# A change to a kernel

A Trainium2 kernel in Tile. Each change is traced through the code before it is run; then its result is given, and at the end why.

## The inputs

From the reference program:

~~~python
D_MODEL = 1024
BATCH = 1
SEQ = 512
DEPTH = 1
DEC_BATCH = 8
DEC_SEQ = 4
PAST_LEN = 4096
PAGE_SIZE = 128
PLE_DIM = 256
D_FF = 2816
EPS = 1e-6
SSD_HEADS = 16
SSD_HEADDIM = 64
SSD_DINNER = SSD_HEADS * SSD_HEADDIM
SSD_STATE = 128
SSD_GROUPS = 2
CONV_W = 4
SSD_CHUNK = 128
CONV_DIM = SSD_DINNER + 2 * SSD_GROUPS * SSD_STATE
HG_HEADS = 8
HG_DK = 128
HG_DV = 128
HG_WIDTH = HG_HEADS * HG_DV
HG_CHUNK = 16
D_MIX = SSD_DINNER + HG_WIDTH
D_IN_PROJ = SSD_DINNER + CONV_DIM + SSD_HEADS + 2 * HG_HEADS * HG_DK + 2 * HG_WIDTH
kernel_name = "hymba_ssd_hgrn2_macaron_step"
_drawn_inputs = setup_inputs
def setup_inputs(seed: int = 0) -> dict:
    key = jax.random.key(seed)
    ks = iter(jax.random.split(key, 40))
    f32 = jnp.float32
    nrm = lambda shape, s: jax.random.normal(next(ks), shape, f32) * s
    gain = lambda shape: 1.0 + nrm(shape, 0.02)
    dt0 = jnp.exp(jax.random.uniform(next(ks), (DEPTH, SSD_HEADS), f32, np.log(1e-3), np.log(1e-1)))
    return {
        "x_prompt": nrm((BATCH, SEQ, D_MODEL), 1.0),
        "x_sample": nrm((DEC_BATCH, DEC_SEQ, D_MODEL), 1.0),
        "state_conv": nrm((DEPTH, DEC_BATCH, CONV_W - 1, CONV_DIM), 1.0),
        "state_ssm": nrm((DEPTH, DEC_BATCH, SSD_HEADS, SSD_HEADDIM, SSD_STATE), 0.1),
        "state_hgrn": nrm((DEPTH, DEC_BATCH, HG_HEADS, HG_DK, HG_DV), 0.3),
        "p_prompt": nrm((DEPTH, BATCH, SEQ, PLE_DIM), 1.0),
        "p_sample": nrm((DEPTH, DEC_BATCH, DEC_SEQ, PLE_DIM), 1.0),
        "norm_ffn1": gain((DEPTH, D_MODEL)),
        "w_ffn1_up": nrm((DEPTH, D_MODEL, 2 * D_FF), D_MODEL ** -0.5),
        "w_ffn1_down": nrm((DEPTH, D_FF, D_MODEL), D_FF ** -0.5),
        "norm_mix": gain((DEPTH, D_MODEL)),
        "w_in": nrm((DEPTH, D_MODEL, D_IN_PROJ), D_MODEL ** -0.5),
        "conv_w": nrm((DEPTH, CONV_W, CONV_DIM), CONV_W ** -0.5),
        "conv_b": nrm((DEPTH, CONV_DIM), 0.02),
        "dt_bias": dt0 + jnp.log(-jnp.expm1(-dt0)),
        "a_log": jnp.log(jax.random.uniform(next(ks), (DEPTH, SSD_HEADS), f32, 1.0, 16.0)),
        "d_skip": gain((DEPTH, SSD_HEADS)),
        "ssd_norm": gain((DEPTH, SSD_DINNER)),
        "hg_lb_logits": nrm((DEPTH + 1, HG_HEADS * HG_DK), 0.1),
        "hg_norm": gain((DEPTH, HG_WIDTH)),
        "w_out": nrm((DEPTH, D_MIX, D_MODEL), D_MIX ** -0.5),
        "norm_ffn2": gain((DEPTH, D_MODEL)),
        "w_ffn2_up": nrm((DEPTH, D_MODEL, 2 * D_FF), D_MODEL ** -0.5),
        "w_ffn2_down": nrm((DEPTH, D_FF, D_MODEL), D_FF ** -0.5),
        "norm_ple": gain((DEPTH, D_MODEL)),
        "w_ple_gate": nrm((DEPTH, D_MODEL, D_MODEL), D_MODEL ** -0.5),
        "w_ple_proj": nrm((DEPTH, PLE_DIM, D_MODEL), PLE_DIM ** -0.5),
        "ple_post_norm": gain((DEPTH, D_MODEL)),
        "norm_final": gain((D_MODEL,)),
    }
def setup_inputs(seed=0):
    import zlib
    import numpy as np
    out = dict(_drawn_inputs(seed))
    spreads = {}
    factors = {'norm_ffn1': 4.821,
     'd_skip': 38.844,
     'ssd_norm': 28.65,
     'hg_norm': 46.838,
     'norm_ffn2': 8.0,
     'norm_ple': 64.0,
     'ple_post_norm': 64.0,
     'norm_final': 7.473}
    for name, (base, spread) in spreads.items():
        noise = np.random.default_rng([zlib.crc32(name.encode()), seed]).standard_normal(out[name].shape)
        drawn = base * np.exp(spread * noise) if base else spread * noise
        out[name] = __import__('jax').numpy.asarray(drawn.astype(out[name].dtype))
    for name, factor in factors.items():
        out[name] = (out[name] * factor).astype(out[name].dtype)
    return out
~~~

## The kernel

This version passes the check below. Parts that the changes do not touch are left out, as marked.

~~~python
from contextlib import ExitStack
import numpy as np
import concourse.bass as bass
import concourse.tile as tile
from concourse import mybir
from concourse._compat import with_exitstack
F32 = mybir.dt.float32
F32R = mybir.dt.float32r
AF = mybir.ActivationFunctionType
ALU = mybir.AluOpType
PSUM = bass.MemoryType.PSUM
DRAM = bass.MemoryType.DRAM
P = 128
T = 544
TP = 512
TS_ = 32
HN = 272
NB = 8
KD = 8
NFF = 22
NH = 8
EPS = 1e-6
VEC = {}
# ... lines 24 to 29 left out
NVEC = _o
CST = {}
# ... lines 32 to 36 left out
NCST = _o
@with_exitstack
def body(ctx, tc, xT, pT, hconv, hssm, hhg, vecs, csts, scanm, w1u, w1d, w_in, w_dt, w_o, w2u, w2d, w_pg, w_pp,
         y_o, conv_o, ssmp_o, hgp_o, ssms_o, hgs_o):
    nc = tc.nc
    V, A, G, PE = nc.vector, nc.scalar, nc.gpsimd, nc.tensor
    def tt(out, a, b, op, eng=None):
        (eng or V).tensor_tensor(out=out, in0=a, in1=b, op=op)
    def stt(out, a, s, b, op0, op1):
        V.scalar_tensor_tensor(out=out, in0=a, scalar=s, in1=b, op0=op0, op1=op1)
    def ts(out, a, s1, op0, s2=None, op1=None, eng=None):
        if s2 is None:
            (eng or V).tensor_scalar(out=out, in0=a, scalar1=s1, scalar2=None, op0=op0)
        else:
            (eng or V).tensor_scalar(out=out, in0=a, scalar1=s1, scalar2=s2, op0=op0, op1=op1)
    def act(out, in_, f, scale=1.0, bias=0.0):
        A.activation(out=out, in_=in_, func=f, scale=scale, bias=bias)
    def f32(t):
        return t.bitcast(F32)
    const = ctx.enter_context(tc.tile_pool(name="const", bufs=1))
    xwp = ctx.enter_context(tc.tile_pool(name="xwp", bufs=1))
    wp = ctx.enter_context(tc.tile_pool(name="wp", bufs=3))
    dram = ctx.enter_context(tc.tile_pool(name="dram", bufs=1, space=DRAM))
    cst = const.tile([P, NCST], F32, name="cst")
    vec = const.tile([P, NVEC], F32, name="vec")
    ones = const.tile([P, P], F32, name="ones")
    epsc = const.tile([P, 1], F32, name="epsc")
    nc.sync.dma_start(vec, vecs)
    G.memset(ones, 1.0)
    G.memset(epsc, EPS)
    def vc(name, i):
        o = VEC[name][0] + i
        return vec[:, o:o + 1]
    def vs(name, a=0, b=None):
        o, w = VEC[name]
        return vec[:, o + a:o + (w if b is None else b)]
    def cs(name):
        o, w = CST[name]
        return cst[:, o:o + w]
    big = ctx.enter_context(tc.tile_pool(name="big", bufs=2, space=PSUM))
    sm = ctx.enter_context(tc.tile_pool(name="sm", bufs=4, space=PSUM))
    def small():
        return sm.tile([P, 512], F32, name="ps_s", tag="s")
    def slab(src, n=KD):
        raw = wp.tile([P, 8, P], F32, name="wraw", tag="wraw")
        hi = wp.tile([P, 8, P], F32R, name="whi", tag="whi")
        lo = wp.tile([P, 8, P], F32R, name="wlo", tag="wlo")
        nc.sync.dma_start(raw[:, :n], src)
        A.copy(hi[:, :n], raw[:, :n])
        tt(lo[:, :n], raw[:, :n], f32(hi[:, :n]), ALU.subtract)
        return hi, lo
    def mm6(ps, whi, wlo, xhi, xlo, start, stop, m=P):
        seq = ((whi, xhi), (whi, xlo), (wlo, xhi))
        for n, (w, x) in enumerate(seq):
            for hf in range(2):
                PE.matmul(ps[:m, hf, :HN], w, x[:, hf * HN:(hf + 1) * HN], start=start and n == 0,
                          stop=stop and n == 2)
    def h2(t):
        return t.rearrange("p (a b) -> p a b", a=2)
    def new_xw(tag):
        return xwp.tile([P, T], F32R, name=tag, tag="xw", bufs=16)
    def split(src, scale):
        hi = new_xw("xwh")
        lo = new_xw("xwl")
        act(hi, src, AF.Copy, scale=scale)
        stt(lo, src, scale, f32(hi), ALU.mult, ALU.subtract)
        return hi, lo
    def inv_rms(out, srcs, n):
        for hf in range(2):
            sl = slice(hf * HN, (hf + 1) * HN)
            ps = small()
            for i, src in enumerate(srcs):
                PE.matmul(ps[:, :HN], ones, src[:, sl], start=i == 0, stop=i == len(srcs) - 1)
            act(out[:, sl], ps[:, :HN], AF.Sqrt, scale=1.0 / n, bias=epsc)
        V.reciprocal(out, out)
    def rms_prep(xs, nname, sqp):
        xw = []
        acc = None
        for k in range(KD):
            xw.append(split(xs[k], vc(nname, k)))
            sq = sqp.tile([P, T], F32, name="sq", tag="sq" if k else "sqa", bufs=2 if k else 1)
            act(sq, xs[k], AF.Square)
            if acc is None:
                acc = sq
            else:
                tt(acc, acc, sq, ALU.add, eng=G if k < 6 else V)
        return xw, acc
    def rms_r(acc):
        r = xwp.tile([P, T], F32, name="r", tag="r", bufs=2)
        inv_rms(r, [acc], 1024)
        return r
    def ffn(xs, nname, wu, wd, fp):
# ... lines 129 to 131 left out
        for j in range(NFF):
            pss = []
            for q in range(2):
                hi, lo = slab(wu[2 * j + q])
                ps = big.tile([P, 2, 512], F32, name="ps_up", tag="big")
# ... lines 137 to 140 left out
                t = fp.tile([P, T], F32, name="ft", tag="ft", bufs=4)
# ... lines 142 to 146 left out
            hh = fp.tile([P, T], F32R, name="hh", tag="h", bufs=44)
            hl = fp.tile([P, T], F32R, name="hl", tag="h", bufs=44)
# ... lines 149 to 151 left out
        for m in range(KD):
            ps = big.tile([P, 2, 512], F32, name="ps_dn", tag="big")
# ... lines 154 to 160 left out
    x_sp = dram.tile([KD, P, T], F32, name="x_sp")
    acs_d = dram.tile([5, 16, P], F32, name="acs_d")
    with tc.tile_pool(name="f1", bufs=1, reuse_waits="tile") as fp:
        xs = []
        for k in range(KD):
            t = fp.tile([P, T], F32, name=f"x{k}")
            nc.scalar.dma_start(t, xT[k])
            xs.append(t)
        nc.sync.dma_start(cst, csts)
        ffn(xs, "n_f1", w1u, w1d, fp)
        for k in range(KD):
            nc.scalar.dma_start(x_sp[k], xs[k])
        xw, acc = rms_prep(xs, "n_mix", fp)
        r = rms_r(acc)
    with tc.tile_pool(name="ma", bufs=28, reuse_waits="tile") as ap:
        def ring(nm, dt=F32):
            return ap.tile([P, T], dt, name=nm, tag="a")
        def proj(src):
            hi, lo = slab(src)
            ps = big.tile([P, 2, 512], F32, name="ps_in", tag="big")
            for k in range(KD):
                mm6(ps, hi[:, k], lo[:, k], xw[k][0], xw[k][1], k == 0, k == KD - 1)
            return ps
        cT = [ring(f"cT{m}") for m in range(12)]
        zs = [ring(f"zs{m}") for m in range(8)]
        with tc.tile_pool(name="ssd", bufs=1, reuse_waits="tile") as sp:
            hist = sp.tile([P, 12, 24], F32, name="hist")
            nc.scalar.dma_start(hist, hconv)
            ncv = sp.tile([P, 12, 27], F32, name="ncv")
            SO = 3 + TP
            for m in range(12):
                ps = proj(w_in[m])
                cin = sp.tile([P, SO + 7 * NB], F32, name="cin", bufs=2)
# ... lines 194 to 202 left out
                L = SO + 7 * NB - 3
                ca = sp.tile([P, SO + 7 * NB], F32, name="ca", bufs=2)
# ... lines 205 to 211 left out
            draw = sp.tile([P, KD, 16], F32, name="draw")
            dhi = sp.tile([P, KD, 16], F32R, name="dhi")
            dlo = sp.tile([P, KD, 16], F32R, name="dlo")
# ... lines 215 to 217 left out
            ps = big.tile([P, 2, 512], F32, name="ps_dt", tag="big")
            for k in range(KD):
                mm6(ps, dhi[:, k], dlo[:, k], xw[k][0], xw[k][1], k == 0, k == KD - 1, m=16)
            dtf = sp.tile([16, T], F32, name="dtf")
# ... lines 222 to 226 left out
            dx = sp.tile([P, 80], F32, name="dx")
            G.memset(dx[:, 64:80], 0.0)
            tt(dx[:, :64], pt[:, :64], vs("dtb", 0, 64), ALU.add)
            tt(dx[:TS_, 64:80], pt[:TS_, 64:80], vs("dtb", 64, 80)[:TS_], ALU.add)
            d1 = sp.tile([P, 80], F32, name="d1")
            d2 = sp.tile([P, 80], F32, name="d2")
            dq = sp.tile([P, 80], F32, name="dq")
            dt_ = sp.tile([P, 80], F32, name="dt_")
            stt(d1, dx, -1.0, dx, ALU.mult, ALU.min)
            act(d1, d1, AF.Exp)
            ts(d2, d1, 2.0, ALU.add)
            V.reciprocal(d2, d2)
            tt(d1, d1, d2, ALU.mult)
            tt(d2, d1, d1, ALU.mult)
            ts(dq, d2, 1.0 / 19, ALU.mult)
            for n in range(17, 1, -2):
                stt(dq, dq, 1.0 / n, d2, ALU.add, ALU.mult)
            stt(dq, dq, 1.0, d1, ALU.add, ALU.mult)
            ts(dq, dq, 2.0, ALU.mult)
            stt(dt_, dx, 0.0, dq, ALU.max, ALU.add)
            av = sp.tile([P, 80], F32, name="av")
            act(av, vs("alog"), AF.Exp)
            da = sp.tile([P, 80], F32, name="da")
            stt(da, av, -1.0, dt_, ALU.mult, ALU.mult)
            pa = small()
            PE.matmul(pa[:, 0:64], cs("triu"), da[:, 0:64], start=True, stop=True)
            PE.matmul(pa[:TS_, 64:80], cs("btri")[:TS_], da[:TS_, 64:80], start=True, stop=True)
            PE.matmul(pa[:, 80:144], cs("stril"), da[:, 0:64], start=True, stop=True)
            PE.matmul(pa[:TS_, 144:160], cs("bstril")[:TS_], da[:TS_, 64:80], start=True, stop=True)
            PE.matmul(pa[:, 160:224], ones, da[:, 0:64], start=True, stop=True)
            dam = sp.tile([TS_, NB, 16], F32, name="dam")
            tt(dam, da[:TS_, 64:80].unsqueeze(1).to_broadcast([TS_, NB, 16]),
               cs("bmask")[:TS_].unsqueeze(2).to_broadcast([TS_, NB, 16]), ALU.mult)
            PE.matmul(pa[:, 224:352], ones[:TS_], dam.rearrange("p a b -> p (a b)"), start=True, stop=True)
            acs = sp.tile([P, 80], F32, name="acs")
            V.tensor_copy(acs[:, :64], pa[:, :64])
            V.tensor_copy(acs[:TS_, 64:80], pa[:TS_, 64:80])
            din = sp.tile([P, 80], F32, name="din")
            act(din[:, :64], pa[:, :64], AF.Exp)
            act(din[:TS_, 64:80], pa[:TS_, 64:80], AF.Exp)
            dend = sp.tile([P, 80], F32, name="dend")
            act(dend[:, :64], pa[:, 80:144], AF.Exp)
            act(dend[:TS_, 64:80], pa[:TS_, 144:160], AF.Exp)
            cdk = sp.tile([P, 192], F32, name="cdk")
            act(cdk, pa[:, 160:352], AF.Exp)
            pr = small()
            prs = small()
            for c in range(4):
                PE.matmul(pr[:16, c * P:(c + 1) * P], da[:, 16 * c:16 * c + 16], cs("triu"), start=True, stop=True)
            PE.matmul(prs[:16, :TS_], da[:TS_, 64:80], cs("btri")[:TS_], start=True, stop=True)
            acr = sp.tile([16, T], F32, name="acr")
            V.tensor_copy(acr[:, :TP], pr[:16])
            V.tensor_copy(acr[:, TP:], prs[:16, :TS_])
            nc.sync.dma_start(acs_d[0:4].rearrange("c h t -> h c t"), acr[:, :TP].rearrange("p (c t) -> p c t", t=P))
            nc.sync.dma_start(acs_d[4][:, :TS_], acr[:, TP:])
            St = [None, None]
            def bc3(t, o, n, w, rows=P):
                return t[:rows, o:o + n].unsqueeze(2).to_broadcast([rows, n, w])
            def ssd_chunk(c, g):
                smpl = c == 4
                n = TS_ if smpl else P
                tsl = slice(c * P, c * P + n)
                co = 16 * c + 8 * g
                Bt = cT[8 + g]
                Ct = cT[10 + g]
                tri = cs("btri")[:TS_] if smpl else cs("triu")
                E = sp.tile([P, 8, P], F32, name="E", bufs=2)
                src = acs_d[c, 8 * g:8 * g + 8, :n]
                nc.sync.dma_start(E[:n, :, :n], src.partition_broadcast(n))
                for h in range(8):
                    ts(E[:n, h, :n], E[:n, h, :n], acs[:n, co + h:co + h + 1], ALU.subtract, 0.0, ALU.min)
                act(E[:n, :, :n], E[:n, :, :n], AF.Exp)
                pc = small()
                PE.matmul(pc[:n, :n], Bt[:, tsl], Ct[:, tsl], start=True, stop=True)
                cb = sp.tile([P, P], F32, name="cb", bufs=2)
                tt(cb[:n, :n], pc[:n, :n], tri, ALU.mult)
                tt(E[:n, :, :n], E[:n, :, :n], cb[:n, :n].unsqueeze(1).to_broadcast([n, 8, n]), ALU.mult)
                px = small()
                for q in range(4):
                    PE.transpose(px[:n, q * P:(q + 1) * P], cT[4 * g + q][:, tsl], cs("ident"))
                xdt = sp.tile([P, 8, 64], F32, name="xdt", bufs=2)
                xde = sp.tile([P, 8, 64], F32, name="xde", bufs=2)
                tt(xdt[:n], px[:n].rearrange("p (h q) -> p h q", q=64), bc3(dt_, co, 8, 64, n), ALU.mult)
                tt(xde[:n], xdt[:n], bc3(dend, co, 8, 64, n), ALU.mult)
                pb = small()
                PE.transpose(pb[:n, :P], Bt[:, tsl], cs("ident"))
                Bk = sp.tile([P, P], F32, name="Bk", bufs=2)
                A.copy(Bk[:n], pb[:n, :P])
                yk = sp.tile([P, 8, 64], F32, name="yk", bufs=2)
                pi = None
                if smpl:
                    Cm = sp.tile([P, NB, TS_], F32, name="Cm", bufs=2)
                    tt(Cm, Ct[:, tsl].unsqueeze(1).to_broadcast([P, NB, TS_]),
                       cs("bcol").rearrange("p (a b) -> p a b", b=TS_), ALU.mult)
                    Bm = sp.tile([TS_, NB, P], F32, name="Bm", tag="E", bufs=2)
                    tt(Bm, Bk[:n].unsqueeze(1).to_broadcast([n, NB, P]),
                       cs("bmask")[:n].unsqueeze(2).to_broadcast([n, NB, P]), ALU.mult)
                    pi = small()
                    for b in range(NB):
                        h0 = sp.tile([P, 512], F32, name="h0", bufs=2)
                        nc.sync.dma_start(h0, hssm[g, b])
                        PE.matmul(pi[:n], Cm[:, b], h0, start=b == 0, stop=b == NB - 1)
                        pu = small()
                        PE.matmul(pu, Bm[:, b], xde[:n].rearrange("p h q -> p (h q)"), start=True, stop=True)
                        hn = sp.tile([P, 8, 64], F32, name="hn", bufs=2)
                        tt(hn, h0.rearrange("p (h q) -> p h q", q=64), bc3(cdk, 64 + 16 * b + 8 * g, 8, 64), ALU.mult)
                        tt(hn, hn, pu.rearrange("p (h q) -> p h q", q=64), ALU.add)
                        nc.sync.dma_start(ssms_o[g, b], hn.rearrange("p h q -> p (h q)"))
                else:
                    pst = small()
                    PE.matmul(pst, Bk, xde.rearrange("p h q -> p (h q)"), start=True, stop=True)
                    So = St[g]
                    if So is not None:
                        pi = small()
                        PE.matmul(pi, Ct[:, tsl], So.rearrange("p h q -> p (h q)"), start=True, stop=True)
                    Sn = sp.tile([P, 8, 64], F32, name=f"S{g}", bufs=2)
                    p3 = pst.rearrange("p (h q) -> p h q", q=64)
                    if So is None:
                        V.tensor_copy(Sn, p3)
                    else:
                        tt(Sn, So, bc3(cdk, co, 8, 64), ALU.mult)
                        tt(Sn, Sn, p3, ALU.add)
                    St[g] = Sn
                    if c == 3:
                        nc.sync.dma_start(ssmp_o[g], Sn.rearrange("p h q -> p (h q)"))
                pn = small()
                for h in range(8):
                    PE.matmul(pn[:n, 64 * h:64 * h + 64], E[:n, h, :n], xdt[:n, h], start=True, stop=True)
                pn3 = pn[:n].rearrange("p (h q) -> p h q", q=64)
                if pi is None:
                    A.copy(yk[:n], pn3)
                else:
                    tt(yk[:n], pi[:n].rearrange("p (h q) -> p h q", q=64), bc3(din, co, 8, 64, n), ALU.mult)
                    tt(yk[:n], yk[:n], pn3, ALU.add)
                py = small()
                yf = yk.rearrange("p h q -> p (h q)")
                for q in range(4):
                    PE.transpose(py[:, q * P:q * P + n], yf[:n, q * P:(q + 1) * P], cs("ident")[:n, :n])
                    stt(cT[4 * g + q][:, tsl], cT[4 * g + q][:, tsl], vc("d_skip", 4 * g + q), py[:, q * P:q * P + n],
                        ALU.mult, ALU.add)
            for c in range(5):
                for g in range(2):
                    ssd_chunk(c, g)
            for m in range(8):
                ps = proj(w_in[12 + m])
                tt(h2(zs[m]), ps[:, :, :HN], h2(r), ALU.mult)
                act(zs[m], zs[m], AF.Silu)
            for g in range(2):
                sqs = []
                for q in range(4):
                    m = 4 * g + q
                    tt(cT[m], cT[m], zs[m], ALU.mult)
                    sq = sp.tile([P, T], F32, name="ysq", tag="ysq", bufs=3)
                    act(sq, cT[m], AF.Square)
                    if q:
                        tt(sqs[0], sqs[0], sq, ALU.add, eng=G if q < 3 else V)
                    else:
                        sqs.append(sq)
                rg = sp.tile([P, T], F32, name="rg", tag="ysq", bufs=3)
                inv_rms(rg, sqs, 512)
                for q in range(4):
                    tt(cT[4 * g + q], cT[4 * g + q], rg, ALU.mult)
        o_hg = []
        with tc.tile_pool(name="hg", bufs=1, reuse_waits="tile") as hp:
            lb = hp.tile([P, 8], F32, name="lb")
            omlb = hp.tile([P, 8], F32, name="omlb")
            lt = hp.tile([P, 8], F32, name="lt")
# ... lines 394 to 397 left out
            act(lt, lt, AF.Exp)
            tt(lt, lt, lb, ALU.add)
            V.reciprocal(lt, lt)
            tt(lb, lb, lt, ALU.mult)
            ts(omlb, lb, -1.0, ALU.mult, 1.0, ALU.add)
            smask = hp.tile([P, 2, T], F32, name="smask")
            nc.scalar.dma_start(smask, scanm)
            ats = []
            for i in range(2):
                at = hp.tile([P, 4, P], F32, name=f"att{i}")
                G.memset(at, 0.0)
                ats.append(at)
            for h in range(NH):
                base = 20 + 4 * h
                def ev(i, nm):
                    ps = proj(w_in[base + i])
                    t = hp.tile([P, T], F32, name=nm, bufs=2)
                    tt(h2(t), ps[:, :, :HN], h2(r), ALU.mult)
                    return t
                f = ev(1, "f")
                act(f, f, AF.Sigmoid)
                ts(f, f, omlb[:, h:h + 1], ALU.mult, lb[:, h:h + 1], ALU.add)
                lf = hp.tile([P, T], F32, name="lf", bufs=2)
                act(lf, f, AF.Ln)
                ts(f, f, -1.0, ALU.mult, 1.0, ALU.add)
                cw = hp.tile([P, T], F32, name="cw", bufs=2)
                bb = hp.tile([P, T], F32, name="bb", bufs=2)
                V.tensor_tensor_scan(cw, smask[:, 0], lf, 0.0, op0=ALU.mult, op1=ALU.add)
                V.tensor_tensor_scan(bb, smask[:, 1], lf, 0.0, op0=ALU.mult, op1=ALU.add)
                mid = hp.tile([P, 16], F32, name="mid", bufs=2)
                V.tensor_copy(mid, cw[:, 15:TP:32])
                bm = hp.tile([P, 4, 4], F32, name="bm", bufs=2)
                V.tensor_copy(bm.rearrange("p a b -> p (a b)"), bb[:, 15:TP:32])
                ends = hp.tile([P, 12], F32, name="ends", bufs=2)
# ... lines 432 to 437 left out
                e1 = hp.tile([P, T], F32, name="e1", bufs=1)
# ... lines 439 to 442 left out
                e2 = hp.tile([P, T], F32, name="e2", bufs=1)
                act(e2[:, :TP], bb[:, :TP], AF.Exp)
                tt(e2[:, :TP], e2[:, :TP], q[:, :TP], ALU.mult)
                dcs = hp.tile([P, 12], F32, name="dcs", bufs=2)
# ... lines 447 to 453 left out
                pw = hp.tile([P, 4, 9], F32, name="pw", bufs=2)
# ... lines 455 to 461 left out
                for i in range(1, 4):
                    kp = hp.tile([P, 4, (i + 1) * 32], F32, name=f"kp{i}", bufs=1)
# ... lines 464 to 480 left out
                vk = hp.tile([P, 4, P], F32, name="vk", bufs=1)
                kk = hp.tile([P, 4, P], F32, name="kk", bufs=1)
# ... lines 483 to 493 left out
                vks = hp.tile([TS_, 2, P], F32, name="vks", bufs=2)
                A.copy(vks.rearrange("p a b -> p (a b)"), pvs[:TS_, :2 * P])
                o = hp.tile([P, T], F32, name="o", bufs=1)
                po = small()
                S = None
                for c in range(4):
                    PE.matmul(po[:, c * P:(c + 1) * P], vk[:, c], at[:, c], start=True, stop=c == 0)
                    if c:
                        PE.matmul(po[:, c * P:(c + 1) * P], S, e2[:, c * P:(c + 1) * P], start=False, stop=True)
                    psS = small()
                    PE.matmul(psS[:, :P], kk[:, c], vk[:, c], start=True, stop=True)
                    Sn = hp.tile([P, P], F32, name="S", bufs=2)
# ... lines 506 to 509 left out
                    S = Sn
                nc.sync.dma_start(hgp_o[h], S)
                A.copy(o[:, :TP], po)
                s0 = hp.tile([P, NB, P], F32, name="s0", bufs=1)
# ... lines 514 to 516 left out
                ass = hp.tile([TS_, TS_], F32, name="ass", bufs=2)
# ... lines 518 to 524 left out
                vb = hp.tile([TS_, NB, P], F32, name="vb", bufs=1)
# ... lines 526 to 537 left out
                sq = hp.tile([P, T], F32, name="osq", tag="lf", bufs=2)
                act(sq, o, AF.Square)
                ro = hp.tile([P, T], F32, name="ro", tag="lf", bufs=2)
                inv_rms(ro, [sq], P)
                oh = ring(f"oh{h}")
                stt(oh, o, vc("hg_norm", h), og, ALU.mult, ALU.mult)
                tt(oh, oh, ro, ALU.mult)
                o_hg.append(oh)
        mo = []
        for k in range(8):
            mo.append(split(cT[k], vc("ssd_norm", k)))
        for k in range(8):
            hi = ring("ohh", F32R)
            lo = ring("ohl", F32R)
            A.copy(hi, o_hg[k])
            tt(lo, o_hg[k], f32(hi), ALU.subtract)
            mo.append((hi, lo))
        with tc.tile_pool(name="mx", bufs=1, reuse_waits="tile") as xp:
            for m in range(KD):
                xt = xp.tile([P, T], F32, name="xre", bufs=3)
                nc.scalar.dma_start(xt, x_sp[m])
                ps = big.tile([P, 2, 512], F32, name="ps_wo", tag="big")
                for s in range(2):
                    hi, lo = slab(w_o[m, :, 8 * s:8 * s + 8])
                    for k in range(8):
                        kk_ = 8 * s + k
                        mm6(ps, hi[:, k], lo[:, k], mo[kk_][0], mo[kk_][1], kk_ == 0, kk_ == 15)
                tt(h2(xt), ps[:, :, :HN], h2(xt), ALU.add)
                nc.scalar.dma_start(x_sp[m], xt)
    with tc.tile_pool(name="f2", bufs=1, reuse_waits="tile") as fp:
        xs = []
        for k in range(KD):
            t = fp.tile([P, T], F32, name=f"xb{k}")
# ... lines 571 to 575 left out
        for k in range(2):
            t = fp.tile([P, T], F32, name="pt", tag="ft", bufs=4)
            nc.scalar.dma_start(t, pT[k])
            hi = fp.tile([P, T], F32R, name="pth", tag="h", bufs=44)
            lo = fp.tile([P, T], F32R, name="ptl", tag="h", bufs=44)
# ... lines 581 to 585 left out
        for q in range(2):
            hi, lo = slab(w_pp[q])
            for mm in range(4):
                ps = big.tile([P, 2, 512], F32, name="ps_e", tag="big")
                for k in range(2):
                    mm6(ps, hi[:, 2 * mm + k], lo[:, 2 * mm + k], ph[k][0], ph[k][1], k == 0, k == 1)
                e = fp.tile([P, T], F32, name="e", tag="h", bufs=44)
                V.tensor_copy(h2(e), ps[:, :, :HN])
                es.append(e)
                sq = fp.tile([P, T], F32, name="esq", tag="h", bufs=44)
# ... lines 596 to 600 left out
        re = fp.tile([P, T], F32, name="re", tag="h", bufs=44)
# ... lines 602 to 604 left out
        for m in range(KD):
            hi, lo = slab(w_pg[m])
            ps = big.tile([P, 2, 512], F32, name="ps_pg", tag="big")
# ... lines 608 to 610 left out
            t = fp.tile([P, T], F32, name="gt", tag="ft", bufs=4)
# ... lines 612 to 615 left out
            sq = fp.tile([P, T], F32, name="sq", tag="sq" if m else "sqa", bufs=2 if m else 1)
# ... lines 617 to 622 left out
        for m in range(KD):
            yo = fp.tile([P, T], F32, name="yo", tag="ft", bufs=4)
            stt(yo, xs[m], vc("n_fin", m), rf, ALU.mult, ALU.mult)
            nc.sync.dma_start(y_o[m], yo)
_INS = ["xT", "pT", "hconv", "hssm", "hhg", "vecs", "csts", "scanm", "w1u", "w1d", "w_in", "w_dt", "w_o", "w2u",
        "w2d", "w_pg", "w_pp"]
_OUTS = [("y", (KD, P, T)), ("conv", (P, 12, 27)), ("ssmp", (2, P, 512)), ("hgp", (NH, P, P)),
         ("ssms", (2, NB, P, 512)), ("hgs", (NH, P, NB, P))]
def _shape_constants():
    s = np.arange(P)
    out = np.zeros((P, NCST), np.float32)
    def put(name, a):
        o, w = CST[name]
        out[:a.shape[0], o:o + w] = a
    put("ident", np.eye(P))
    put("triu", s[:, None] <= s[None, :])
    put("stril", s[:, None] > s[None, :])
    q = np.arange(TS_)
    same = (q[:, None] // 4) == (q[None, :] // 4)
    put("btri", same & (q[:, None] <= q[None, :]))
    put("bstril", same & (q[:, None] > q[None, :]))
    put("bmask", (q[:, None] // 4) == np.arange(NB)[None, :])
    put("bcol", np.broadcast_to(((q[None, :] // 4) == np.arange(NB)[:, None]).reshape(1, 256), (P, 256)))
    sc = np.ones((P, 2, T), np.float32)
    sc[:, 0, 0:TP:32] = 0
    sc[:, 1, 0:TP:P] = 0
    sc[:, :, TP::4] = 0
    return out, sc
def _tiles(w, order=None):
    k, m = w.shape
    return w.reshape(k // P, P, m // P, P).transpose(2, 1, 0, 3)
def _layout(i):
    a = {n: np.asarray(v) for n, v in i.items()}
# ... lines 656 to 662 left out
    rep = lambda v: np.broadcast_to(np.tile(np.asarray(v).reshape(16), 5)[None], (P, 80))
    parts = {"n_f1": col(a["norm_ffn1"]), "n_mix": col(a["norm_mix"]),
# ... lines 665 to 668 left out
             "dtb": rep(a["dt_bias"]), "alog": rep(a["a_log"])}
    d["vecs"] = np.concatenate([parts[n] for n in VEC], 1)
    d["csts"], d["scanm"] = _shape_constants()
    def up(w):
        t = _tiles(w)
        return np.stack([t[:NFF], t[NFF:]], 1).reshape(2 * NFF, P, KD, P)
    d["w1u"], d["w2u"] = up(a["w_ffn1_up"][0]), up(a["w_ffn2_up"][0])
    d["w1d"], d["w2d"] = _tiles(a["w_ffn1_down"][0]), _tiles(a["w_ffn2_down"][0])
    w = a["w_in"][0]
    z, xbc, dtw, q, f, v, og = np.split(w, [1024, 2560, 2576, 3600, 4624, 5648], axis=1)
    hd = np.stack([_tiles(t) for t in (q, f, v, og)], 1).reshape(32, P, KD, P)
    d["w_in"] = np.concatenate([_tiles(xbc), _tiles(z), hd], 0)
    d["w_dt"] = dtw.reshape(KD, P, 16).transpose(1, 0, 2)
    d["w_o"] = _tiles(a["w_out"][0])
    d["w_pg"] = _tiles(a["w_ple_gate"][0])
# ... lines 684 to 686 left out
def kernel(**inputs):
# ... lines 688 to 693 left out
    for name in _INS:
        arr = np.ascontiguousarray(lay[name])
        arrays[f"in_{name}"] = arr
        args.append(nc.dram_tensor(f"in_{name}", arr.shape, mybir.dt.from_np(arr.dtype), kind="ExternalInput").ap())
    for name, shape in _OUTS:
        args.append(nc.dram_tensor(f"out_{name}", shape, F32, kind="ExternalOutput").ap())
# ... lines 700 to 704 left out
    cv = g["conv"].transpose(1, 0, 2).reshape(1536, 27)
# ... lines 706 to 714 left out
~~~

## The check

Each version is built for the chip and then run in the instruction-level simulator with its race detector on. The run must end, and the outputs must be finite and agree with the reference within bounds. A version can fail by a data race, a semaphore race, a deadlock, NaN or inf, wrong values, a read of memory that it has not written, or a refusal by the build. The simulator fills memory that was never written with NaN and refuses most reads of bytes that still belong to an earlier tile. Tile gives a tile its slot at its first write; tiles of one tag take their slots in the order in which the code first writes them, while other ready work may be reordered; a deadlock over slots is found when the kernel is built.

## Change 1, to the kernel above

~~~diff
--- before.py
+++ after.py
@@ -6,6 +6,7 @@
 from concourse._compat import with_exitstack
 F32 = mybir.dt.float32
 F32R = mybir.dt.float32r
+BF16 = mybir.dt.bfloat16
 AF = mybir.ActivationFunctionType
 ALU = mybir.AluOpType
 PSUM = bass.MemoryType.PSUM
@@ -28,6 +29,7 @@
     VEC[_n] = (_o, _w)
     _o += _w
 NVEC = _o
+UNITS = [[(0, 0), (0, 1)], [(1, 0), (1, 1)], [(2, 0)], [(2, 1)], [(3, 0)], [(3, 1)], [(4, 0)], [(4, 1)]]
 CST = {}
 _o = 0
 for _n, _w in (("ident", 128), ("triu", 128), ("stril", 128), ("btri", 32), ("bstril", 32), ("bmask", 8),
@@ -36,7 +38,7 @@
     _o += _w
 NCST = _o
 @with_exitstack
-def body(ctx, tc, xT, pT, hconv, hssm, hhg, vecs, csts, scanm, w1u, w1d, w_in, w_dt, w_o, w2u, w2d, w_pg, w_pp,
+def body(ctx, tc, xT, pT, hconv, hssm, hhg, vecs, csts, w1u, w1d, w_in, w_dt, w_o, w2u, w2d, w_pg, w_pp,
          y_o, conv_o, ssmp_o, hgp_o, ssms_o, hgs_o):
     nc = tc.nc
     V, A, G, PE = nc.vector, nc.scalar, nc.gpsimd, nc.tensor
@@ -172,7 +174,7 @@
             nc.scalar.dma_start(x_sp[k], xs[k])
         xw, acc = rms_prep(xs, "n_mix", fp)
         r = rms_r(acc)
-    with tc.tile_pool(name="ma", bufs=28, reuse_waits="tile") as ap:
+    with tc.tile_pool(name="ma", bufs=20, reuse_waits="tile") as ap:
         def ring(nm, dt=F32):
             return ap.tile([P, T], dt, name=nm, tag="a")
         def proj(src):
@@ -182,8 +184,10 @@
                 mm6(ps, hi[:, k], lo[:, k], xw[k][0], xw[k][1], k == 0, k == KD - 1)
             return ps
         cT = [ring(f"cT{m}") for m in range(12)]
-        zs = [ring(f"zs{m}") for m in range(8)]
-        with tc.tile_pool(name="ssd", bufs=1, reuse_waits="tile") as sp:
+        with ExitStack() as mix:
+            dp = mix.enter_context(tc.tile_pool(name="dtp", bufs=1, reuse_waits="tile"))
+            cvs = ExitStack()
+            sp = cvs.enter_context(tc.tile_pool(name="cv", bufs=1, reuse_waits="tile"))
             hist = sp.tile([P, 12, 24], F32, name="hist")
             nc.scalar.dma_start(hist, hconv)
             ncv = sp.tile([P, 12, 27], F32, name="ncv")
@@ -231,7 +235,7 @@
             d1 = sp.tile([P, 80], F32, name="d1")
             d2 = sp.tile([P, 80], F32, name="d2")
             dq = sp.tile([P, 80], F32, name="dq")
-            dt_ = sp.tile([P, 80], F32, name="dt_")
+            dt_ = dp.tile([P, 80], F32, name="dt_")
             stt(d1, dx, -1.0, dx, ALU.mult, ALU.min)
             act(d1, d1, AF.Exp)
             ts(d2, d1, 2.0, ALU.add)
@@ -246,7 +250,7 @@
             stt(dt_, dx, 0.0, dq, ALU.max, ALU.add)
             av = sp.tile([P, 80], F32, name="av")
             act(av, vs("alog"), AF.Exp)
-            da = sp.tile([P, 80], F32, name="da")
+            da = dp.tile([P, 80], F32, name="da")
             stt(da, av, -1.0, dt_, ALU.mult, ALU.mult)
             pa = small()
             PE.matmul(pa[:, 0:64], cs("triu"), da[:, 0:64], start=True, stop=True)
@@ -258,16 +262,16 @@
             tt(dam, da[:TS_, 64:80].unsqueeze(1).to_broadcast([TS_, NB, 16]),
                cs("bmask")[:TS_].unsqueeze(2).to_broadcast([TS_, NB, 16]), ALU.mult)
             PE.matmul(pa[:, 224:352], ones[:TS_], dam.rearrange("p a b -> p (a b)"), start=True, stop=True)
-            acs = sp.tile([P, 80], F32, name="acs")
+            acs = dp.tile([P, 80], F32, name="acs")
             V.tensor_copy(acs[:, :64], pa[:, :64])
             V.tensor_copy(acs[:TS_, 64:80], pa[:TS_, 64:80])
-            din = sp.tile([P, 80], F32, name="din")
+            din = dp.tile([P, 80], F32, name="din")
             act(din[:, :64], pa[:, :64], AF.Exp)
             act(din[:TS_, 64:80], pa[:TS_, 64:80], AF.Exp)
-            dend = sp.tile([P, 80], F32, name="dend")
+            dend = dp.tile([P, 80], F32, name="dend")
             act(dend[:, :64], pa[:, 80:144], AF.Exp)
             act(dend[:TS_, 64:80], pa[:TS_, 144:160], AF.Exp)
-            cdk = sp.tile([P, 192], F32, name="cdk")
+            cdk = dp.tile([P, 192], F32, name="cdk")
             act(cdk, pa[:, 160:352], AF.Exp)
             pr = small()
             prs = small()
@@ -279,7 +283,10 @@
             V.tensor_copy(acr[:, TP:], prs[:16, :TS_])
             nc.sync.dma_start(acs_d[0:4].rearrange("c h t -> h c t"), acr[:, :TP].rearrange("p (c t) -> p c t", t=P))
             nc.sync.dma_start(acs_d[4][:, :TS_], acr[:, TP:])
-            St = [None, None]
+            cvs.close()
+            sp = mix.enter_context(tc.tile_pool(name="ssd", bufs=1, reuse_waits="tile"))
+            hp = mix.enter_context(tc.tile_pool(name="hg", bufs=1, reuse_waits="tile"))
+            St = [sp.tile([P, 8, 64], F32, name=f"S{g}") for g in range(2)]
             def bc3(t, o, n, w, rows=P):
                 return t[:rows, o:o + n].unsqueeze(2).to_broadcast([rows, n, w])
             def ssd_chunk(c, g):
@@ -290,7 +297,7 @@
                 Bt = cT[8 + g]
                 Ct = cT[10 + g]
                 tri = cs("btri")[:TS_] if smpl else cs("triu")
-                E = sp.tile([P, 8, P], F32, name="E", bufs=2)
+                E = sp.tile([P, 8, P], F32, name="E", bufs=1)
                 src = acs_d[c, 8 * g:8 * g + 8, :n]
                 nc.sync.dma_start(E[:n, :, :n], src.partition_broadcast(n))
                 for h in range(8):
@@ -298,96 +305,68 @@
                 act(E[:n, :, :n], E[:n, :, :n], AF.Exp)
                 pc = small()
                 PE.matmul(pc[:n, :n], Bt[:, tsl], Ct[:, tsl], start=True, stop=True)
-                cb = sp.tile([P, P], F32, name="cb", bufs=2)
+                cb = sp.tile([P, P], F32, name="cb", bufs=1)
                 tt(cb[:n, :n], pc[:n, :n], tri, ALU.mult)
                 tt(E[:n, :, :n], E[:n, :, :n], cb[:n, :n].unsqueeze(1).to_broadcast([n, 8, n]), ALU.mult)
                 px = small()
                 for q in range(4):
                     PE.transpose(px[:n, q * P:(q + 1) * P], cT[4 * g + q][:, tsl], cs("ident"))
-                xdt = sp.tile([P, 8, 64], F32, name="xdt", bufs=2)
-                xde = sp.tile([P, 8, 64], F32, name="xde", bufs=2)
+                xdt = sp.tile([P, 8, 64], F32, name="xdt", bufs=1)
+                xde = sp.tile([P, 8, 64], F32, name="xde", bufs=1)
                 tt(xdt[:n], px[:n].rearrange("p (h q) -> p h q", q=64), bc3(dt_, co, 8, 64, n), ALU.mult)
                 tt(xde[:n], xdt[:n], bc3(dend, co, 8, 64, n), ALU.mult)
                 pb = small()
                 PE.transpose(pb[:n, :P], Bt[:, tsl], cs("ident"))
-                Bk = sp.tile([P, P], F32, name="Bk", bufs=2)
+                Bk = sp.tile([P, P], F32, name="Bk", bufs=1)
                 A.copy(Bk[:n], pb[:n, :P])
-                yk = sp.tile([P, 8, 64], F32, name="yk", bufs=2)
+                yk = sp.tile([P, 8, 64], F32, name="yk", bufs=1)
+                pn = small()
+                for h in range(8):
+                    PE.matmul(pn[:n, 64 * h:64 * h + 64], E[:n, h, :n], xdt[:n, h], start=True, stop=True)
+                A.copy(yk[:n], pn[:n].rearrange("p (h q) -> p h q", q=64))
                 pi = None
                 if smpl:
-                    Cm = sp.tile([P, NB, TS_], F32, name="Cm", bufs=2)
+                    Cm = sp.tile([P, NB, TS_], F32, name="Cm", bufs=1)
                     tt(Cm, Ct[:, tsl].unsqueeze(1).to_broadcast([P, NB, TS_]),
                        cs("bcol").rearrange("p (a b) -> p a b", b=TS_), ALU.mult)
-                    Bm = sp.tile([TS_, NB, P], F32, name="Bm", tag="E", bufs=2)
+                    Bm = sp.tile([TS_, NB, P], F32, name="Bm", tag="E", bufs=1)
                     tt(Bm, Bk[:n].unsqueeze(1).to_broadcast([n, NB, P]),
                        cs("bmask")[:n].unsqueeze(2).to_broadcast([n, NB, P]), ALU.mult)
                     pi = small()
                     for b in range(NB):
-                        h0 = sp.tile([P, 512], F32, name="h0", bufs=2)
+                        h0 = sp.tile([P, 512], F32, name="h0", bufs=3)
                         nc.sync.dma_start(h0, hssm[g, b])
                         PE.matmul(pi[:n], Cm[:, b], h0, start=b == 0, stop=b == NB - 1)
                         pu = small()
                         PE.matmul(pu, Bm[:, b], xde[:n].rearrange("p h q -> p (h q)"), start=True, stop=True)
-                        hn = sp.tile([P, 8, 64], F32, name="hn", bufs=2)
-                        tt(hn, h0.rearrange("p (h q) -> p h q", q=64), bc3(cdk, 64 + 16 * b + 8 * g, 8, 64), ALU.mult)
-                        tt(hn, hn, pu.rearrange("p (h q) -> p h q", q=64), ALU.add)
-                        nc.sync.dma_start(ssms_o[g, b], hn.rearrange("p h q -> p (h q)"))
+                        h3 = h0.rearrange("p (h q) -> p h q", q=64)
+                        tt(h3, h3, bc3(cdk, 64 + 16 * b + 8 * g, 8, 64), ALU.mult)
+                        tt(h0, h0, pu, ALU.add)
+                        nc.sync.dma_start(ssms_o[g, b], h0)
                 else:
                     pst = small()
                     PE.matmul(pst, Bk, xde.rearrange("p h q -> p (h q)"), start=True, stop=True)
-                    So = St[g]
-                    if So is not None:
+                    S_ = St[g]
+                    p3 = pst.rearrange("p (h q) -> p h q", q=64)
+                    if c == 0:
+                        V.tensor_copy(S_, p3)
+                    else:
                         pi = small()
-                        PE.matmul(pi, Ct[:, tsl], So.rearrange("p h q -> p (h q)"), start=True, stop=True)
-                    Sn = sp.tile([P, 8, 64], F32, name=f"S{g}", bufs=2)
-                    p3 = pst.rearrange("p (h q) -> p h q", q=64)
-                    if So is None:
-                        V.tensor_copy(Sn, p3)
-                    else:
-                        tt(Sn, So, bc3(cdk, co, 8, 64), ALU.mult)
-                        tt(Sn, Sn, p3, ALU.add)
-                    St[g] = Sn
+                        PE.matmul(pi, Ct[:, tsl], S_.rearrange("p h q -> p (h q)"), start=True, stop=True)
+                        tt(S_, S_, bc3(cdk, co, 8, 64), ALU.mult)
+                        tt(S_, S_, p3, ALU.add)
                     if c == 3:
-                        nc.sync.dma_start(ssmp_o[g], Sn.rearrange("p h q -> p (h q)"))
-                pn = small()
-                for h in range(8):
-                    PE.matmul(pn[:n, 64 * h:64 * h + 64], E[:n, h, :n], xdt[:n, h], start=True, stop=True)
-                pn3 = pn[:n].rearrange("p (h q) -> p h q", q=64)
-                if pi is None:
-                    A.copy(yk[:n], pn3)
-                else:
-                    tt(yk[:n], pi[:n].rearrange("p (h q) -> p h q", q=64), bc3(din, co, 8, 64, n), ALU.mult)
-                    tt(yk[:n], yk[:n], pn3, ALU.add)
+                        nc.sync.dma_start(ssmp_o[g], S_.rearrange("p h q -> p (h q)"))
+                if pi is not None:
+                    tt(xdt[:n], pi[:n].rearrange("p (h q) -> p h q", q=64), bc3(din, co, 8, 64, n), ALU.mult)
+                    tt(yk[:n], yk[:n], xdt[:n], ALU.add)
                 py = small()
                 yf = yk.rearrange("p h q -> p (h q)")
                 for q in range(4):
                     PE.transpose(py[:, q * P:q * P + n], yf[:n, q * P:(q + 1) * P], cs("ident")[:n, :n])
                     stt(cT[4 * g + q][:, tsl], cT[4 * g + q][:, tsl], vc("d_skip", 4 * g + q), py[:, q * P:q * P + n],
                         ALU.mult, ALU.add)
-            for c in range(5):
-                for g in range(2):
-                    ssd_chunk(c, g)
-            for m in range(8):
-                ps = proj(w_in[12 + m])
-                tt(h2(zs[m]), ps[:, :, :HN], h2(r), ALU.mult)
-                act(zs[m], zs[m], AF.Silu)
-            for g in range(2):
-                sqs = []
-                for q in range(4):
-                    m = 4 * g + q
-                    tt(cT[m], cT[m], zs[m], ALU.mult)
-                    sq = sp.tile([P, T], F32, name="ysq", tag="ysq", bufs=3)
-                    act(sq, cT[m], AF.Square)
-                    if q:
-                        tt(sqs[0], sqs[0], sq, ALU.add, eng=G if q < 3 else V)
-                    else:
-                        sqs.append(sq)
-                rg = sp.tile([P, T], F32, name="rg", tag="ysq", bufs=3)
-                inv_rms(rg, sqs, 512)
-                for q in range(4):
-                    tt(cT[4 * g + q], cT[4 * g + q], rg, ALU.mult)
-        o_hg = []
-        with tc.tile_pool(name="hg", bufs=1, reuse_waits="tile") as hp:
+            o_hg = []
             lb = hp.tile([P, 8], F32, name="lb")
             omlb = hp.tile([P, 8], F32, name="omlb")
             lt = hp.tile([P, 8], F32, name="lt")
@@ -400,8 +379,11 @@
             V.reciprocal(lt, lt)
             tt(lb, lb, lt, ALU.mult)
             ts(omlb, lb, -1.0, ALU.mult, 1.0, ALU.add)
-            smask = hp.tile([P, 2, T], F32, name="smask")
-            nc.scalar.dma_start(smask, scanm)
+            smask = hp.tile([P, 2, T], BF16, name="smask")
+            G.memset(smask, 1.0)
+            G.memset(smask[:, 0, 0:TP:32], 0.0)
+            G.memset(smask[:, 1, 0:TP:P], 0.0)
+            G.memset(smask[:, :, TP::4], 0.0)
             ats = []
             for i in range(2):
                 at = hp.tile([P, 4, P], F32, name=f"att{i}")
@@ -411,7 +393,7 @@
                 base = 20 + 4 * h
                 def ev(i, nm):
                     ps = proj(w_in[base + i])
-                    t = hp.tile([P, T], F32, name=nm, bufs=2)
+                    t = hp.tile([P, T], F32, name=nm, tag=nm, bufs=2)
                     tt(h2(t), ps[:, :, :HN], h2(r), ALU.mult)
                     return t
                 f = ev(1, "f")
@@ -493,7 +475,7 @@
                 PE.transpose(pvs[:TS_, P:2 * P], bb[:, TP:], cs("ident"))
                 vks = hp.tile([TS_, 2, P], F32, name="vks", bufs=2)
                 A.copy(vks.rearrange("p a b -> p (a b)"), pvs[:TS_, :2 * P])
-                o = hp.tile([P, T], F32, name="o", bufs=1)
+                o = hp.tile([P, T], F32, name="o", tag="q", bufs=2)
                 po = small()
                 S = None
                 for c in range(4):
@@ -543,22 +525,43 @@
                 stt(oh, o, vc("hg_norm", h), og, ALU.mult, ALU.mult)
                 tt(oh, oh, ro, ALU.mult)
                 o_hg.append(oh)
-        mo = []
-        for k in range(8):
-            mo.append(split(cT[k], vc("ssd_norm", k)))
-        for k in range(8):
-            hi = ring("ohh", F32R)
-            lo = ring("ohl", F32R)
-            A.copy(hi, o_hg[k])
-            tt(lo, o_hg[k], f32(hi), ALU.subtract)
-            mo.append((hi, lo))
+                for c, g in UNITS[h]:
+                    ssd_chunk(c, g)
         with tc.tile_pool(name="mx", bufs=1, reuse_waits="tile") as xp:
+            mo = []
+            for k in range(8):
+                hi = xp.tile([P, T], F32R, name="ohh", tag="ohl", bufs=16)
+                lo = xp.tile([P, T], F32R, name="ohl", tag="ohl", bufs=16)
+                A.copy(hi, o_hg[k])
+                tt(lo, o_hg[k], f32(hi), ALU.subtract)
+                mo.append((hi, lo))
+            for g in range(2):
+                sqs = []
+                for q in range(4):
+                    m = 4 * g + q
+                    ps = proj(w_in[12 + m])
+                    z = xp.tile([P, T], F32, name="z", bufs=2)
+                    tt(h2(z), ps[:, :, :HN], h2(r), ALU.mult)
+                    act(z, z, AF.Silu)
+                    tt(cT[m], cT[m], z, ALU.mult)
+                    sq = xp.tile([P, T], F32, name="ysq", tag="ysq", bufs=3)
+                    act(sq, cT[m], AF.Square)
+                    if q:
+                        tt(sqs[0], sqs[0], sq, ALU.add, eng=G if q < 3 else V)
+                    else:
+                        sqs.append(sq)
+                rg = xp.tile([P, T], F32, name="rg", bufs=2)
+                inv_rms(rg, sqs, 512)
+                for q in range(4):
+                    m = 4 * g + q
+                    tt(cT[m], cT[m], rg, ALU.mult)
+                    mo.append(split(cT[m], vc("ssd_norm", m)))
             for m in range(KD):
                 xt = xp.tile([P, T], F32, name="xre", bufs=3)
                 nc.scalar.dma_start(xt, x_sp[m])
                 ps = big.tile([P, 2, 512], F32, name="ps_wo", tag="big")
                 for s in range(2):
-                    hi, lo = slab(w_o[m, :, 8 * s:8 * s + 8])
+                    hi, lo = slab(w_o[m, :, 8 - 8 * s:16 - 8 * s])
                     for k in range(8):
                         kk_ = 8 * s + k
                         mm6(ps, hi[:, k], lo[:, k], mo[kk_][0], mo[kk_][1], kk_ == 0, kk_ == 15)
@@ -624,7 +627,7 @@
             yo = fp.tile([P, T], F32, name="yo", tag="ft", bufs=4)
             stt(yo, xs[m], vc("n_fin", m), rf, ALU.mult, ALU.mult)
             nc.sync.dma_start(y_o[m], yo)
-_INS = ["xT", "pT", "hconv", "hssm", "hhg", "vecs", "csts", "scanm", "w1u", "w1d", "w_in", "w_dt", "w_o", "w2u",
+_INS = ["xT", "pT", "hconv", "hssm", "hhg", "vecs", "csts", "w1u", "w1d", "w_in", "w_dt", "w_o", "w2u",
         "w2d", "w_pg", "w_pp"]
 _OUTS = [("y", (KD, P, T)), ("conv", (P, 12, 27)), ("ssmp", (2, P, 512)), ("hgp", (NH, P, P)),
          ("ssms", (2, NB, P, 512)), ("hgs", (NH, P, NB, P))]
@@ -643,11 +646,7 @@
     put("bstril", same & (q[:, None] > q[None, :]))
     put("bmask", (q[:, None] // 4) == np.arange(NB)[None, :])
     put("bcol", np.broadcast_to(((q[None, :] // 4) == np.arange(NB)[:, None]).reshape(1, 256), (P, 256)))
-    sc = np.ones((P, 2, T), np.float32)
-    sc[:, 0, 0:TP:32] = 0
-    sc[:, 1, 0:TP:P] = 0
-    sc[:, :, TP::4] = 0
-    return out, sc
+    return out
 def _tiles(w, order=None):
     k, m = w.shape
     return w.reshape(k // P, P, m // P, P).transpose(2, 1, 0, 3)
@@ -668,7 +667,7 @@
              "n_ple": col(a["norm_ple"]), "ple_post": col(a["ple_post_norm"]), "n_fin": col(a["norm_final"]),
              "dtb": rep(a["dt_bias"]), "alog": rep(a["a_log"])}
     d["vecs"] = np.concatenate([parts[n] for n in VEC], 1)
-    d["csts"], d["scanm"] = _shape_constants()
+    d["csts"] = _shape_constants()
     def up(w):
         t = _tiles(w)
         return np.stack([t[:NFF], t[NFF:]], 1).reshape(2 * NFF, P, KD, P)
~~~

### Trace

1. Hunks in order.
 - `BF16` and `UNITS` are added; `scanm` leaves the signature.
 - `ma` goes from 28 to 20 slots and the eight `zs` rings go.
 - Pools: `dtp` (dp), then `cv` (sp), closed after the `acs_d` stores; then `ssd` (sp again) and `hg` (hp) open together.
 - `dt_`, `da`, `acs`, `din`, `dend`, `cdk` move to dp. `St` becomes two in-place tiles.
 - `ssd_chunk`: tags fall to one slot, `h0` gets three, `hn` goes, `pn` moves up, and `xdt` is reused for the `pi` term.
 - `smask` becomes bf16, built by `G.memset`. `ev` gets `tag=nm`; `o` joins tag "q".
 - Chunks run inside the head loop. Gate, group norm and splits move to `mx`; the `w_o` halves are swapped.
 - Host: `scanm` leaves `_INS` and `_layout`.

2. Arguments. `_INS` now has "csts" followed by "w1u", and the signature has `csts, w1u`. `_shape_constants` returns one array and `d["csts"]` takes it. The orders match.

3. Names. `ssd_chunk` reads `sp` late, so every call sees the `ssd` pool. Its `h`, `q`, `c`, `g` are local, so `for h in range(8)` cannot disturb the head index. In `for c, g in UNITS[h]` the outer names are rebound only after the head's own `c` loop. No printed head line rebinds `dt_`, `acs`, `din`, `dend`, `cdk`, `r` or `xw`. Lines left out in the head cannot be checked.

4. Does anything read a `cv` tile after `cvs.close()`? `hist`, `ncv`, `cin`, `ca`, `draw`, `dhi`, `dlo`, `dtf`, `dx`, `d1`, `d2`, `dq`, `av`, `dam` and `acr` are all last used above the close, `acr` by the two `acs_d` stores. What `ssd_chunk` reads comes from dp. Pools close in the order cv, hg, ssd, dtp, the reverse of opening.

5. Units. h=0: (0,0),(0,1); h=1: (1,0),(1,1); h=2..7: (2,0),(2,1),(3,0),(3,1),(4,0),(4,1). That is ten units, each g in rising c. `S_` is first written by `V.tensor_copy(S_, p3)` at c=0; at c=1 `pi` reads the old state, then `S_` is scaled and `p3` added. At c=3 it is stored. The matmul read before the scale is a tracked write-after-read.

6. One-slot `E` with `Bm` on tag "E": can `Bm` wait on `E` while `E` waits on `Bm`? The last readers of `E` are the `pn` matmuls, and the changed code writes them before `Bm`. They read only `E` and `xdt`, and their `pn` is first written ahead of `pi` and the `pu` tiles, so `E` is released without `Bm`. Next unit's `E` waits for the `pu` matmuls reading `Bm`, all earlier work. No cycle.

7. `xdt` reuse. Its readers are `tt(xde[:n], xdt[:n], ...)` and the `pn` matmuls, both before `tt(xdt[:n], pi[:n]...)`. At c=0 `pi` is None and `yk` is `pn` alone, as formerly. At c=4 only 32 rows are written and only `[:n]` is read.

8. Sample loop. b=0: `h0` is loaded, read by the `pi` matmul, scaled through `h3` by `cdk` columns 64+8g.., `pu` is added, and the tile is stored. b=3 needs the first slot back, which the store of b=0 frees. b=7 closes `pi`. `pu` is the only PSUM input of its add. `h0`, `pu` and `ssms_o[g, b]` are [128,512].

9. PSUM. `big` takes 2×2 banks and `sm` four, eight in all. In a sample unit `pn` is freed by `A.copy(yk...)`; `pi` is held through eight `pu`, leaving three slots. In a prompt unit `pst` and `pi` coexist, and `pi` does not need `pst` freed. `py` comes last. Nothing from a later head is demanded.

10. `smask`. `G.memset(smask, 1.0)` writes all 2×544 elements, then zeros at 0:512:32 in row 0, 0:512:128 in row 1, and 512::4 in both: the removed host arithmetic. 0 and 1 are exact in bf16. The scan's other input and its outputs `cw`, `bb` stay F32. The Trainium skill's Vector engine page says compute is FP32 internally, which covers a bf16 mask; on mixing dtypes in a scan it does not say more.

11. `o` on tag "q", two slots: order q0, o0, q1, o1. `q1` waits for readers of `q0`, `o1` for `stt(oh, o, ...)` of head 0. All are earlier. The `ev` call that names "q" is left out; both shapes are [P, T].

12. Space at the widest moment, in bytes per partition, small tiles padded to 32.
 - const: `cst` 712×4=2848, `ones` 512, `epsc` 32; `vec` has widths left out, about 308 columns, 1232: 4624.
 - xwp 18×2176=39168; wp 9×4096=36864; ma 20×2176=43520; dtp 5×320+768=2368.
 - ssd: S 4096, E 4096, cb 512, xdt/xde/yk 6144, Bk 512, Cm 1024, h0 6144: 22528.
 - hg: lb.. 96, smask 2176, att 4096, four `ev` tags 17408, lf/cw/bb 13056, e1/e2 4352, small 832, kp 4608, vk/kk 4096, vks 2048, S 1024, s0 4096, ass 256, vb 4096: 62240.
 Total 211312. The Trainium skill's SBUF page gives about 208 KiB usable. The margin is about 1,500, resting on four `ev` tags and the estimated `vec`. It fits on what is printed, narrowly.

13. Rings: 12 `cT` plus 8 `oh` make 20, and nothing else calls `ring`. No slot is reused.

14. `split` inside `mx`: tag "xw" has 16 slots, all held by `xw[k]`. After g=0 `mo.append(split(cT[m], ...))` asks for slots, yet g=1 still calls `proj(w_in[12 + m])` reading every `xw[k]`. Deadlock? The release of `xw[0]` waits for the projections m=4..7. Those need `wraw/whi/wlo`, `big`, `r`, `z`, and none is held by a pending split: `z` of g=0 is freed by its multiply, `ysq` by `inv_rms`, `rg` has two slots. The "xw" first writes keep their order among themselves, and the slab copies on ScalarE are other ready work that may go ahead. So g=1 projects first, the slots free, and the splits follow. A delay, with no cycle. No overwrite either, since the slot is given only after release.

15. `mx` counts: "ohl" 16 slots for 16 tiles; z 2, ysq 3, rg 2, xre 3. Four `ysq` per group: `sqs[0]` stays, the other three rotate over two slots, each freed by its add. Bytes 26×2176=56576, well inside after hg closes.

16. Output order. `mo[0..7]` are heads, `mo[8..15]` SSD. s=0 loads `w_o` 8:16 (heads), s=1 loads 0:8. kk_=0 starts and 15 stops. Rows agree with weights, and the `ssd_norm` index m matches g=0 then g=1.

17. `cT` order: the gate multiplies in `mx` after all units have written `cT[4g+q][:, tsl]` for the five slices, covering 0..543. Tracked dependences order them.

18. Weighing. No certain fault is found. The riskiest new access is the `split` write into "xw" slots ahead of the g=1 projections; it closes because `proj(w_in[12 + m])` needs nothing a split holds. The second risk is the margin of about 1,500 bytes, which depends on unseen names. The forecast is that it will pass.

Verdict before the run: it passes the check (chance of passing: 76 in 100).

### Result

The version passed the check.

## Why change 1 passed

A near version deadlocked:

~~~text
DeadlockException: Deadlock detected!
Tile Cm_8807 (needed by I-8808, InstTensorTensor from kernel.py::46) is waiting for a slot of tag 'Cm' (without tag= or offset=, a tile's tag is its name) of pool 'ssd' (bufs=1); all of that tag's slots are held by Cm_8300.
Tile h0_8329 (needed by I-8330, InstDMACopy from kernel.py::334) is waiting for a slot of tag 'h0' (without tag= or offset=, a tile's tag is its name) of pool 'ssd' (bufs=3); all of that tag's slots are held by h0_8305, h0_8313, h0_8321.
Tile Bm_8302 (needed by I-8303, InstTensorTensor from kernel.py::46) is waiting for a slot of tag 'E' of pool 'ssd' (bufs=1); all of that tag's slots are held by E_8270.
[cut]
~~~

From that version to this one:

~~~diff
--- before.py
+++ after.py
@@ -321,4 +321,8 @@
                 A.copy(Bk[:n], pb[:n, :P])
                 yk = sp.tile([P, 8, 64], F32, name="yk", bufs=1)
+                pn = small()
+                for h in range(8):
+                    PE.matmul(pn[:n, 64 * h:64 * h + 64], E[:n, h, :n], xdt[:n, h], start=True, stop=True)
+                A.copy(yk[:n], pn[:n].rearrange("p (h q) -> p h q", q=64))
                 pi = None
                 if smpl:
@@ -354,13 +358,7 @@
                     if c == 3:
                         nc.sync.dma_start(ssmp_o[g], S_.rearrange("p h q -> p (h q)"))
-                pn = small()
-                for h in range(8):
-                    PE.matmul(pn[:n, 64 * h:64 * h + 64], E[:n, h, :n], xdt[:n, h], start=True, stop=True)
-                pn3 = pn[:n].rearrange("p (h q) -> p h q", q=64)
-                if pi is None:
-                    A.copy(yk[:n], pn3)
-                else:
-                    tt(yk[:n], pi[:n].rearrange("p (h q) -> p h q", q=64), bc3(din, co, 8, 64, n), ALU.mult)
-                    tt(yk[:n], yk[:n], pn3, ALU.add)
+                if pi is not None:
+                    tt(xdt[:n], pi[:n].rearrange("p (h q) -> p h q", q=64), bc3(din, co, 8, 64, n), ALU.mult)
+                    tt(yk[:n], yk[:n], xdt[:n], ALU.add)
                 py = small()
                 yf = yk.rearrange("p h q -> p (h q)")
~~~

The tightest place is the sample unit (c = 4), where `Bm` shares the one-slot tag "E" with `E`. In this version the loop `PE.matmul(pn[:n, 64 * h:64 * h + 64], E[:n, h, :n], xdt[:n, h], ...)` is written before `Bm`. The last readers of `E` therefore need nothing that `Bm` feeds, and the slot comes free.

In the near version that loop stood after the sample loop. Its `pn` was also a later "s" tile than the eight `pu`, and tiles of one tag are first written in code order. So `pn` followed `pu`, `pu` read `Bm`, and `Bm` waited for `E`, which waited for `pn`. The message prints that wait: `Bm_8302` waits for tag 'E', held by `E_8270`. The other two lines likely follow from it. `h0_8329` lacks a slot because the three held `h0` tiles need `pu`, and `Cm_8807` is likely the next sample unit's.

Moving `pn` up means `yk` receives it by `A.copy` first. The `pi` term then goes through `xdt`, whose readers, the `xde` multiply and the `pn` loop, come earlier. The rule, first writes in code order and a slot freed only after its readers, comes from the stated check and the message.

On a chip. No chip run of this version is shown, and a pass in the simulator leaves that open.

The trace in hindsight. Step 6 decided it: it asked whether `Bm` and `E` could wait on each other and closed it with the moved `pn` loop, the cycle that the near version's message shows. Step 6 did not name why `pn` trailed `pu` in the other order; tag "s" gives that. Step 18 ranked the "xw" splits and the space margin above it. The pass settles both doubts: the build placed the pools and found no cycle at the splits. The margin of about 1,500 bytes in step 12 rested on widths of `vec` and on head tiles in left-out lines, so the figure itself stays a guess. Step 11's order of `q` and `o` also leaned on a left-out `ev` call.

To carry over. When a change cuts a shared tag to one slot, check for each tile that takes the slot next that every reader of the holder is written before any work that needs the new tile, counting the PSUM tag's own first-write order.
